# A change to a kernel

A Trainium2 kernel in Tile for eight cores. Each change is traced through the code before it is run; then its result is given, and at the end why.

## The inputs

From the reference program:

~~~python
D_MODEL = 1024
BATCH = 1
SEQ = 512
DEPTH = 2
GRID_W = 64
CTX_LEN = 256
N_MIXERS = 2
N_RWKV = (DEPTH + 1) // 2
N_GLA = DEPTH // 2
NORM_EPS = 1e-6
RWKV_HEAD = 64
RWKV_HEADS = D_MODEL // RWKV_HEAD
DECAY_LORA = 64
ICLR_LORA = 64
GATE_LORA = 128
RWKV_GN_EPS = 64e-5
GLA_HEADS = 4
GLA_QK = D_MODEL // 2
GLA_DK = GLA_QK // GLA_HEADS
GLA_DV = D_MODEL // GLA_HEADS
GLA_GATE_RANK = 16
GLA_GATE_NORM = 16.0
GLA_CHUNK = 64
GLA_CONV_CH = 2 * GLA_QK + D_MODEL
GLA_IN = GLA_CONV_CH + D_MODEL + 2 * GLA_GATE_RANK
CONV_K = 3
PEER_HEADS = 8
N_KEYS = 128
N_EXPERTS = N_KEYS * N_KEYS
PEER_QDIM = 256
PEER_TOPK = 16
PEER_BLOCK = 128
kernel_name = "hybrid_rwkv7_gla_peer_dit"
~~~

The reference program's inputs, by name, type and shape, before any split over the cores:

~~~text
x: bfloat16 [1, 512, 1024]
c: bfloat16 [1, 1024]
ctx: bfloat16 [1, 256, 1024]
c_ctx: bfloat16 [1024]
ada_w: bfloat16 [2, 1024, 6144]
ada_b: bfloat16 [2, 6144]
norm_mix: bfloat16 [2, 1024]
norm_ffn: bfloat16 [2, 1024]
rw_mix: bfloat16 [1, 6, 1024]
rw_w_rkv: bfloat16 [1, 3, 1024, 1024]
rw_w0: bfloat16 [1, 2, 1024]
rw_w1: bfloat16 [1, 2, 1024, 64]
rw_w2: bfloat16 [1, 2, 64, 1024]
rw_a0: bfloat16 [1, 2, 1024]
rw_a1: bfloat16 [1, 2, 1024, 64]
rw_a2: bfloat16 [1, 2, 64, 1024]
rw_g1: bfloat16 [1, 1024, 128]
rw_g2: bfloat16 [1, 128, 1024]
rw_k_k: bfloat16 [1, 1024]
rw_k_a: bfloat16 [1, 1024]
rw_r_k: bfloat16 [1, 16, 64]
rw_ln_w: bfloat16 [1, 1024]
rw_ln_b: bfloat16 [1, 1024]
rw_w_o: bfloat16 [1, 1024, 1024]
gla_w_in: bfloat16 [1, 1024, 3104]
gla_conv: bfloat16 [1, 3, 3, 1, 2048]
gla_gk_up: bfloat16 [1, 2, 16, 512]
gla_gk_b: bfloat16 [1, 2, 512]
gla_head_norm: bfloat16 [1, 256]
gla_w_o: bfloat16 [1, 1024, 1024]
peer_wq: bfloat16 [2, 1024, 2048]
peer_keys: bfloat16 [2, 8, 2, 128, 128]
peer_u: bfloat16 [2, 16384, 1024]
peer_v: bfloat16 [2, 16384, 1024]
final_norm: bfloat16 [1024]
~~~

## The kernel

This version passes the check below. Parts that the changes do not touch are left out, as marked.

~~~python
import concourse.bass as bass
import concourse.tile as tile
from concourse import mybir
F = mybir.dt
ACT = mybir.ActivationFunctionType
ALU = mybir.AluOpType
AX = mybir.AxisListType
GRP = [list(range(8))]
ALL8 = ("core_a", "core_b", "hbm")
KB = 1024
def input_shard_spec():
    return {
        "ada_w": (None, None, ALL8),
        "ada_b": (None, ALL8),
        "rw_w2": (None, None, None, ALL8),
        "rw_a2": (None, None, None, ALL8),
        "rw_g2": (None, None, ALL8),
        "rw_w0": (None, None, ALL8),
        "rw_a0": (None, None, ALL8),
        "rw_k_k": (None, ALL8),
        "rw_k_a": (None, ALL8),
        "rw_r_k": (None, ALL8, None),
        "rw_ln_w": (None, ALL8),
# ... lines 24 to 29 stand in the diff
        self.tc, self.nc, self.ins, self.outs = tc, tc.nc, ins, outs
        self.big, self.per, self.psp = big, per, psp
        self.n = 0
        self.cc = 0
    def b(self, name, shape, dt, off):
        self.n += 1
        return self.big.tile(shape, dt, name=f"{name}_{self.n}", offset=int(off * KB))
    def p(self, name, shape, dt):
        self.n += 1
        return self.per.tile(shape, dt, name=f"{name}_{self.n}")
    def ps(self, shape, dt=F.float32):
        self.n += 1
        return self.psp.tile(shape, dt, name=f"ps_{self.n}", tag="ps")
# ... lines 43 to 46 left out
    def gather(self, dst, src, pat):
        tc = self.tc
        with tc.collective(replica_groups=GRP, shared_outs=[dst], sems=1) as cc:
            inc = cc.remote_dma_broadcast_einops(dst, src, remote_sem=cc.sems[0], repeat=pat)
            cc.wait_inc(cc.sems[0], inc, acquire=[dst])
    def a2a(self, dst, src, pat):
        tc = self.tc
        with tc.collective(replica_groups=GRP, shared_outs=[dst], sems=1) as cc:
            inc = cc.remote_dma_broadcast_einops(dst, src, remote_sem=cc.sems[0], rearrange=pat)
            cc.wait_inc(cc.sems[0], inc, acquire=[dst])
# ... lines 57 to 60 left out
        for _ in range(iters):
# ... lines 62 to 68 left out
        ps = self.ps([128, n])
# ... lines 70 to 82 left out
        self.idh = self.p("idh", [128, 128], F.float16)
        v.tensor_copy(self.idh[:], idf[:])
        self.idb = self.p("idb", [128, 128], F.bfloat16)
# ... lines 86 to 88 left out
        self.fi = self.p("fi", [128, 128], F.int32)
        g.iota(self.fi[:], [[1, 128]], base=0, channel_multiplier=0)
        self.ih = self.p("ih", [128, 128], F.float16)
# ... lines 92 to 102 left out
    def vectors(self):
        nc, I = self.nc, self.ins
# ... lines 105 to 123 left out
        pt = self.ps([128, 128], F.bfloat16)
# ... lines 125 to 137 left out
    def ada(self, l, off):
# ... lines 139 to 142 left out
        ps = self.ps([128, 12])
# ... lines 144 to 149 left out
        mod = self.p("mod", [128, 8, 12], F.float32)
        self.gather(mod[:], mine[:].rearrange("p j s -> p (j s)"), "R p f -> S p R f")
        self.mod[l] = mod[:].rearrange("p r (j s) -> p (r j) s", s=2)
    def modAB(self, l, kind, gcol):
        nc = self.nc
        A = self.p("modA", [128, 8, 2], F.float32)
# ... lines 156 to 159 left out
    def load_x(self):
        nc, I = self.nc, self.ins
# ... lines 162 to 171 left out
    def stage_in(self):
        nc, v = self.nc, self.nc.vector
        ps = self.ps([128, 8, 128], F.bfloat16)
# ... lines 175 to 178 left out
        xT = self.xT = self.p("xT", [128, 8, 96], F.float32)
# ... lines 180 to 185 left out
    def project0(self, wts):
        nc, v = self.nc, self.nc.vector
        A, B = self.modAB(0, 0, 16)
        xn = self.xn
        hP = self.b("hP", [128, 8, 100], F.float32, 143)
        for s, (lo, hi) in enumerate(((0, 66), (66, 100))):
# ... lines 192 to 198 left out
        for (o, n, c0) in ((0, 64, 1), (64, 32, 67)):
# ... lines 200 to 210 left out
        ps = self.ps([128, 3, 96])
# ... lines 212 to 221 left out
        src = self.b("rkvs", [128, 8, 3, 96], F.float16, 122.5)
        for q, j in enumerate((0, 2, 3)):
            for half in range(2):
                ps = self.ps([128, 4, 96])
                for s in range(4):
                    S = 4 * half + s
                    for k in range(8):
                        nc.tensor.matmul(ps[:, s, :], lhsT=wts[q][:, k, S * 128:S * 128 + 128], rhs=xj[j][:, k, :], start=k == 0, stop=k == 7)
                nc.scalar.copy(src[:, 4 * half:4 * half + 4, q, :], ps[:])
        rkv = self.rkv = self.b("rkvr", [128, 8, 288], F.float16, 113)
        self.a2a(rkv[:], src[:].rearrange("p s q t -> p s (q t)"), "R p S f -> S p R f")
    def rwkv_masks(self):
        nc, v, g = self.nc, self.nc.vector, self.nc.gpsimd
        pi = self.b("pi", [128, 128], F.int32, 176)
        g.iota(pi[:], [[0, 128]], base=0, channel_multiplier=1)
        self.mk, self.lvl = [], []
        xo = self.b("xo", [128, 128], F.int32, 176.5)
# ... lines 239 to 245 stand in the diff
            self.mk.append(m)
        self.mg = []
        for d in range(2):
            m = self.p(f"mg{d}", [128, 128], F.uint16)
            v.scalar_tensor_tensor(m[:], xo[:], 64.0, self.mk[d][:, 1, :], ALU.is_lt, ALU.mult)
            self.mg.append(m)
        for d in range(2):
            neg = self.b(f"neg{d}", [128, 128], F.float32, 178 + 0.5 * d)
            v.tensor_scalar(neg[:], self.mk[1 - d][:, 0, :], -1.0, None, ALU.mult)
            lv = self.b(f"lvl{d}", [128, 7, 128], F.float16, 16 + 1.75 * d)
            for j in range(7):
                v.scalar_tensor_tensor(ge[:, 0, :], xo[:], float(1 << j), neg[:], ALU.is_ge, ALU.mult)
                v.scalar_tensor_tensor(ge[:, 1, :], xo[:], float(2 << j), neg[:], ALU.is_ge, ALU.mult)
                v.tensor_tensor(ge[:, 0, :], ge[:, 0, :], ge[:, 1, :], ALU.subtract)
                if j:
                    v.tensor_tensor(lv[:, j, :], ge[:, 0, :], self.idf[:], ALU.add)
                else:
                    v.tensor_copy(lv[:, j, :], ge[:, 0, :])
            self.lvl.append(lv)
        self.MKLB = self.b("MKLB", [128, 24, 512], F.float16, 127)
        self.Lm = self.b("Lm", [128, 24, 128], F.float16, 151)
        self.ABD = self.b("ABD", [128, 12, 128], F.float16, 157)
        self.SBD = self.b("SBD", [128, 12, 128], F.float16, 160)
    def rwkv_zero(self):
# ... lines 270 to 276 stand in the diff
        v.memset(self.bd[:], 0.0)
        v.memset(self.bd[0:64, 0:1], 1.0)
# ... lines 279 to 289 stand in the diff
                nc.tensor.transpose(ps[0:12, i, :], bt[:, 3 * q + i, :], self.idf[:])
            v.tensor_copy(self.E[:, 3 * q:3 * q + 3, :], ps[0:12, 0:3, :])
    def rwkv(self):
# ... lines 293 to 301 left out
        R, Kt, V = (self.b(nm, [128, 768], F.float16, 166 + 1.5 * q) for q, nm in enumerate("rkv"))
        for q, t in enumerate((R, Kt, V)):
# ... lines 304 to 309 left out
        ps = self.ps([128, 12])
# ... lines 311 to 315 left out
        pt = self.ps([12, 128])
# ... lines 317 to 330 left out
        half = self.p("half", [128, 4], F.float32)
# ... lines 332 to 338 left out
        for d in range(2):
# ... lines 340 to 392 left out
            for q, srcv in enumerate((qk[:, :, 0, :], ki[:], bi[:])):
                t = self.b(f"u{d}{q}", [128, 6, 128], F.float16, 175 + 1.5 * q if d == 0 else 179.5 + 1.5 * q)
                (g if q == 2 else v).tensor_tensor(t[:], srcv.bitcast(F.float32), esb, ALU.mult)
                outs3.append(t)
            tmd = []
            for q, t in enumerate(outs3):
                pt = self.ps([128, 6, 128], F.float16)
                for i in range(6):
                    nc.tensor.transpose(pt[:, i, :], t[:, i, :], self.idh[:])
                if q == 0:
                    for h in range(2):
                        n0 = h * 12 + d * 6
                        s.copy(KV[:, n0:n0 + 6, 0:64], pt[:, :, h * 64:h * 64 + 64])
                else:
                    m = self.b(f"tm{d}{q}", [128, 6, 128], F.float16, 121 + 3 * d + 1.5 * (q - 1))
                    s.copy(m[:], pt[:])
# ... lines 409 to 414 stand in the diff
                n0 = h * 12 + d * 6
                for i in range(6):
                    ps = self.ps([128, 512])
                    rhs = QK[d][hs, i, :, :].rearrange("p a b -> p (a b)")
# ... lines 419 to 424 stand in the diff
                        nc.tensor.matmul(ps[:, i, :], lhsT=QK[d][hs, 3 * q + i, 0, :], rhs=BI[d][hs, 3 * q + i, :], start=True, stop=True)
                    v.copy_predicated(Lm[:, n0 + 3 * q:n0 + 3 * q + 3, :], self.mk[1 - d][:, 0, :].unsqueeze(1).to_broadcast([128, 3, 128]), ps[:])
        T = self.b("T", [128, 24, 128], F.float16, 64)
        TT = self.b("TT", [128, 24, 128], F.float16, 70)
        X = self.b("X", [128, 24, 128], F.float16, 76)
        bc = lambda ap, n: ap.unsqueeze(1).to_broadcast([128, n, 128])
        for h in range(2):
            for d in range(2):
# ... lines 433 to 435 left out
                v.tensor_tensor(T[:, sl, :], T[:, sl, :], bc(self.idh[:], 6), ALU.add)
                v.tensor_tensor(TT[:, sl, :], MKLB[:, sl, 256:384], bc(self.lvl[1 - d][:, 0, :], 6), ALU.mult)
                v.tensor_tensor(TT[:, sl, :], TT[:, sl, :], bc(self.idh[:], 6), ALU.add)
# ... lines 439 to 498 left out
        S = self.b("S", [128, 12, 64], F.float32, 94)
        S16 = self.b("S16", [128, 12, 64], F.float16, 97)
        order = [[0, 1, 2, 3, 4, 5], [1, 0, 5, 4, 3, 2]]
        for step in range(5):
            for d in range(2):
                a_, b_ = 6 * d + order[d][step], 6 * d + order[d][step + 1]
# ... lines 505 to 515 left out
        wg = self.b("wg", [128, 6, 128], F.float32, 101.5)
# ... lines 517 to 558 left out
        st = self.b("st", [128, 4, 12], F.float32, 67)
# ... lines 560 to 572 left out
        for i in range(6):
            nc.tensor.transpose(pz[:, i, :], z16[:, i, :], self.idh[:])
        zs = self.b("zs", [128, 8, 96], F.float16, 73)
        s.copy(zs[:, :, 64:96], pz[:, 0:2, :].rearrange("p i (o t) -> p (i o) t", t=32))
        v.tensor_copy(zs[:, :, 0:64], pz[:, 2:6, :].rearrange("p i (o t) -> p (i o) t", t=64))
        zr = self.b("zr", [128, 8, 96], F.float16, 75)
        self.a2a(zr[:], zs[:], "R p S f -> S p R f")
        self.out_proj(zr, self.wo, 96, 0)
    def out_proj(self, zr, wo, n, l):
        nc, v = self.nc, self.nc.vector
        m2 = self.mod[l][:, 16:24, :]
        for q in range(2):
            ps = self.ps([128, 4, n])
# ... lines 586 to 600 stand in the diff
        self.code = self.p("code", [128, 54], F.int32)
# ... lines 602 to 638 stand in the diff
        rs = self.rstd_cols(self.xT[:, :, 0:n], n, off, off + 3)
        xn = self.b("xn2", [128, 8, n], F.float32, off)
        h = self.b("h2", [128, 8, n], F.float16, off + 4.5)
        v.tensor_tensor(xn[:], self.xT[:, :, 0:n], rs[:].unsqueeze(1).to_broadcast([128, 8, n]), ALU.mult)
        for s_, (lo, hi) in enumerate(((0, 64), (64, 96))):
            if lo >= n:
                continue
# ... lines 646 to 784 stand in the diff
        e.dma_start(wg[:, :, 256:384], re(W[:, bass.ds(pid * 128 + 1024, 128)]))
# ... lines 786 to 798 stand in the diff
        pt = self.ps([128, 32], F.bfloat16)
        nc.tensor.transpose(pt[:, 0:30], G[:, :], self.idb[0:30, 0:30])
        gv = self.gv = self.p("gv", [128, 30], F.float32)
        v.tensor_copy(gv[:], pt[:, 0:30])
        half = self.p("gvh", [128, 28], F.float32)
# ... lines 804 to 820 stand in the diff
            g.memset(t[:].rearrange("p a b -> p (a b)").bitcast(F.int32), 0)
            zl.append(t)
            if i:
                t = self.b(f"zc{i}", [128, 258], F.float16, 136 + 0.75 * i)
                g.memset(t[:].bitcast(F.int32), 0)
            zc.append(t)
        def proj(c0, m, lat):
            n, o, w = (512, 0, 64) if lat else (256, 64, 32)
            ps = self.ps([m, 8, w])
            for k in range(8):
                nc.tensor.matmul(ps[:], lhsT=wg[:, k, c0:c0 + m], rhs=hA[:, :, k, o:o + w], start=k == 0, stop=k == 7)
            return ps
        lr = self.b("lr", [32, 768], F.float16, 138.5)
        s.copy(lr[:, 256:768].rearrange("p (a b) -> p a b", a=8), proj(512, 32, True)[:])
        s.copy(lr[:, 0:256].rearrange("p (a b) -> p a b", a=8), proj(512, 32, False)[:])
# ... lines 836 to 841 left out
        src = self.b("osg", [128, 8, 2, 64], F.float16, 140)
        pg = proj(384, 128, True)
        tg = self.b("tgg", [128, 512], F.float32, 142)
# ... lines 845 to 862 stand in the diff
            for t in range(9):
                a, b_ = t // 3, t % 3
                nc.tensor.matmul(ps[:], lhsT=self.dg[:, 9 * i + t, :], rhs=zl[i][:, a:a + 8, b_:b_ + 64], start=t == 0, stop=t == 8)
            pf = ps[:].rearrange("p a b -> p (a b)")
            o = outs[i]
            s.activation(o[:, 256:768], pf, ACT.Tanh)
            v.scalar_tensor_tensor(o[:, 256:768], o[:, 256:768], 1.0, pf, ALU.add, ALU.mult)
            if i:
                ps = self.ps([128, 256])
                for t in range(3):
                    nc.tensor.matmul(ps[:], lhsT=self.dg[:, 9 * i + 3 + t, :], rhs=zc[i][:, t:t + 256], start=t == 0, stop=t == 2)
                s.activation(o[:, 0:256], ps[:], ACT.Tanh)
                v.scalar_tensor_tensor(o[:, 0:256], o[:, 0:256], 1.0, ps[:], ALU.add, ALU.mult)
        v16 = self.b("v16g", [128, 768], F.float16, 165)
        v.tensor_copy(v16[:], vv[:])
        Vt = self.b("Vtg", [128, 6, 128], F.float16, 166.5)
        pt = self.ps([128, 6, 128], F.float16)
# ... lines 880 to 882 left out
        rst = self.b("rst64", [128, 768], F.float32, 168)
# ... lines 884 to 890 left out
        for d in range(2):
# ... lines 892 to 901 left out
            s.activation(E1[:], Dl, ACT.Exp, scale=1.0 / 16)
            s.activation(Dl, Dl, ACT.Exp, scale=-1.0 / 16)
# ... lines 904 to 910 left out
                nc.tensor.matmul(ps[:, i, :], lhsT=kd[:, i * 128:i * 128 + 128], rhs=qd[:, i * 128:i * 128 + 128], start=True, stop=True)
            v.copy_predicated(AT[:, d, :, :], self.mg[d][:].unsqueeze(1).to_broadcast([128, 4, 128]), ps[:])
# ... lines 913 to 923 stand in the diff
            qdec.append(qe)
            kt = self.b(f"kt{d}", [128, 6, 128], F.float16, 132 + 1.5 * d)
            pt = self.ps([128, 6, 128], F.float16)
            for i in range(6):
                nc.tensor.transpose(pt[:, i, :], k16[:, i * 128:i * 128 + 128], self.idh[:])
            s.copy(kt[:], pt[:])
            S = Sst[d]
            for z, ch in enumerate(order[d]):
                if z >= 4:
                    if True:
# ... lines 934 to 939 stand in the diff
                nx = S[:, (z + 1) % 2, :]
                if z == 0:
                    v.tensor_copy(nx, ps[:])
                else:
                    v.scalar_tensor_tensor(nx, S[:, z % 2, :], dl[:, ch:ch + 1], ps[:], ALU.mult, ALU.add)
        po = self.ps([128, 4, 128])
        for i in range(4):
            mm = []
            for d in range(2):
                mm.append((po[:, i, :], Vt[:, 2 + i, :], AT[:, d, i, :]))
# ... lines 950 to 960 left out
        ps = self.ps([128, 4, 64])
        for hh in range(4):
# ... lines 963 to 981 left out
        ps = self.ps([128, 4, 128], F.bfloat16)
# ... lines 983 to 992 left out
def kernel(tc, ins, outs):
    nc = tc.nc
    with tc.sbuf_pool(name="per", bufs=1) as per, tc.sbuf_pool(name="big", bufs=1) as big, tc.psum_pool(name="psp", bufs=8) as psp:
        k = K(tc, ins, outs, big, per, psp)
        k.mod = {}
# ... lines 998 to 1020 left out
        nc.scalar.dma_start(lrow[:, 0:128], ins["rw_ln_w"][:, :])
        nc.scalar.dma_start(lrow[:, 128:256], ins["rw_ln_b"][:, :])
# ... lines 1023 to 1026 left out
        onesb = k.p("onesb", [1, 128], F.bfloat16)
        nc.vector.memset(onesb[:], 1.0)
        ps = k.ps([128, 256])
        nc.tensor.matmul(ps[:], lhsT=onesb[:], rhs=lrow[:], start=True, stop=True)
        k.lnr = k.p("lnr", [128, 2, 128], F.float32)
        nc.vector.tensor_copy(k.lnr[:].rearrange("p a b -> p (a b)"), ps[:])
        hid = k.hida[:].rearrange("p r (q t) -> p r q t", q=3)
# ... lines 1034 to 1052 stand in the diff
~~~

## The check

Each version is built for the chip and then run in the instruction-level simulator with its race detector on. The run must end, and the outputs must be finite and agree with the reference within bounds. A version can fail by a data race, a semaphore race, a deadlock, NaN or inf, wrong values, a read of memory that it has not written, or a refusal by the build. The simulator fills memory that was never written with NaN and refuses most reads of bytes that still belong to an earlier tile. Tile gives a tile its slot at its first write; tiles of one tag take their slots in the order in which the code first writes them, while other ready work may be reordered; a deadlock over slots is found when the kernel is built.

## Change 1, to the kernel above

~~~diff
--- before.py
+++ after.py
@@ -24,6 +24,8 @@
         "rw_ln_b": (None, ALL8),
         "peer_u": (None, ALL8, None),
         "peer_v": (None, ALL8, None),
+        "peer_wq": (None, None, ALL8),
+        "peer_keys": (None, ALL8, None, None, None),
     }
 class K:
     def __init__(self, tc, ins, outs, big, per, psp):
@@ -239,7 +241,7 @@
         v.tensor_tensor(xo[:], pi[:], self.fi[:], ALU.bitwise_xor)
         ge = self.b("ge", [128, 2, 128], F.float32, 177)
         for d in range(2):
-            m = self.b(f"mk{d}", [128, 4, 128], F.uint16, 28 + d)
+            m = self.b(f"mk{d}", [128, 4, 128], F.uint16, 19.5 + d)
             st, inc = (ALU.is_lt, ALU.is_le) if d == 0 else (ALU.is_gt, ALU.is_ge)
             for q in range(4):
                 v.tensor_tensor(m[:, q, :], pi[:], self.fi[:], (st, inc)[q % 2])
@@ -270,7 +272,7 @@
         nc, v, g = self.nc, self.nc.vector, self.nc.gpsimd
         for t in (self.MKLB, self.Lm, self.ABD, self.SBD):
             g.memset(t[:].rearrange("p a b -> p (a b)").bitcast(F.int32), 0)
-        self.rst = self.b("rst", [128, 768], F.float32, 22)
+        self.rst = self.b("rst", [128, 768], F.float32, 21.5)
         v.memset(self.rst[:], 1.0)
         v.memset(self.rst[:].rearrange("p (a b) -> p a b", a=6)[:, :, 0:1], 0.0)
         self.bd = self.p("hsel", [128, 2], F.float32)
@@ -279,11 +281,11 @@
         v.memset(self.bd[64:128, 1:2], 1.0)
         self.bdr = self.p("hselr", [128, 2], F.float32r)
         v.tensor_copy(self.bdr[:], self.bd[:])
-        bt = self.b("bdx", [128, 6, 12], F.float32, 30)
+        bt = self.p("bdx", [128, 6, 12], F.float32)
         v.memset(bt[:], 0.0)
         for i in range(6):
             v.tensor_copy(bt[:, i, 2 * i:2 * i + 2], self.bd[:])
-        self.E = self.b("E", [12, 6, 128], F.float32, 25)
+        self.E = self.b("E", [12, 6, 128], F.float32, 24.5)
         for q in range(2):
             ps = self.ps([128, 4, 128])
             for i in range(3):
@@ -409,6 +411,7 @@
                     tmd.append(m)
             QK.append(qk), KI.append(ki), BI.append(bi), Rd.append(rd), tm.append(tmd)
         MKLB, Lm = self.MKLB, self.Lm
+        ujobs = self.u_jobs(0, (163.0, 25.0))
         for h in range(2):
             hs = slice(64 * h, 64 * h + 64)
             for d in range(2):
@@ -419,6 +422,8 @@
                     nc.tensor.matmul(ps[:, 0:256], lhsT=KI[d][hs, i, :], rhs=rhs, start=True, stop=True)
                     nc.tensor.matmul(ps[:, 256:512], lhsT=BI[d][hs, i, :], rhs=rhs, start=True, stop=True)
                     v.copy_predicated(MKLB[:, n0 + i, :], self.mk[d][:].rearrange("p a b -> p (a b)"), ps[:])
+                    if ujobs and i % 3:
+                        ujobs.pop(0)()
                 for q in range(2):
                     ps = self.ps([128, 3, 128])
                     for i in range(3):
@@ -586,15 +591,15 @@
             for o in range(4):
                 for k in range(8):
                     nc.tensor.matmul(ps[:, o, :], lhsT=wo[:, k, (4 * q + o) * 128:(4 * q + o) * 128 + 128], rhs=zr[:, k, :], start=k == 0, stop=k == 7)
-            self.resid(ps, m2, q, n)
-    def resid(self, ps, m, q, n):
+            self.resid(ps, m2, q, 0, n)
+    def resid(self, ps, m, q, c0, n):
         nc, v = self.nc, self.nc.vector
-        t = self.b("rsd", [128, 4, n], F.float32, 78)
+        t = self.b("rsd", [128, 4, n], F.float32, 182.5)
         for s_, (lo, hi) in enumerate(((0, 64), (64, 96))):
-            if lo >= n:
-                continue
-            v.tensor_tensor(t[:, :, lo:hi], ps[:, :, lo:hi], m[:, 4 * q:4 * q + 4, s_:s_ + 1].to_broadcast([128, 4, hi - lo]), ALU.mult)
-        x = self.xT[:, 4 * q:4 * q + 4, 0:n]
+            lo, hi = max(lo - c0, 0), min(hi - c0, n)
+            if lo < hi:
+                v.tensor_tensor(t[:, :, lo:hi], ps[:, :, lo:hi], m[:, 4 * q:4 * q + 4, s_:s_ + 1].to_broadcast([128, 4, hi - lo]), ALU.mult)
+        x = self.xT[:, 4 * q:4 * q + 4, c0:c0 + n]
         v.tensor_tensor(x, x, t[:], ALU.add)
     def peer_consts(self):
         nc, v, g = self.nc, self.nc.vector, self.nc.gpsimd
@@ -602,37 +607,47 @@
         self.rects = ((0, 1, 16, 0), (1, 1, 8, 16), (2, 2, 5, 24), (4, 4, 3, 34), (8, 8, 1, 46))
         for a0, na, nb, off in self.rects:
             g.iota(self.code[:, off:off + na * nb].rearrange("p (a b) -> p a b", a=na), [[16, na], [1, nb]], base=16 * a0, channel_multiplier=0)
+        sel = self.sel = self.p("sel", [48, 3, 240], F.float16)
+        v.memset(sel[:], 0.0)
+        for e in range(3):
+            g.affine_select(sel[:, e, 112:128], sel[:, e, 112:128], [[-1, 16]], ALU.not_equal, 1.0, base=-16 * e, channel_multiplier=1)
         self.ia = self.p("ia", [128, 16, 16], F.float16)
         v.tensor_copy(self.ia[:], self.ih[:, 0:16].unsqueeze(2).to_broadcast([128, 16, 16]))
-    def peer_load(self, l):
+    def wq_load(self, l, off):
+        nc, v, I = self.nc, self.nc.vector, self.ins
+        w = self.b("wqh", [128, 8, 256], F.bfloat16, off)
+        nc.sync.dma_start(w[:], I["peer_wq"][l].rearrange("(k p) e -> p k e", p=128))
+        kn = self.p("keysn", [128, 2, 128], F.bfloat16)
+        nc.sync.dma_start(kn[:], I["peer_keys"][l, 0].rearrange("e n c -> n e c"))
+        kT = self.p("kT", [128, 2, 128], F.bfloat16)
+        self.wq[l], self.kT[l] = w, kT
+        def finish():
+            ps = self.ps([128, 2, 128], F.bfloat16)
+            for e in range(2):
+                nc.tensor.transpose(ps[:, e, :], kn[:, e, :], self.idb[:])
+            v.tensor_copy(kT[:], ps[:])
+        return finish
+    def u_jobs(self, l, slots):
         nc, v, s = self.nc, self.nc.vector, self.nc.scalar
-        I = self.ins
-        kn = self.b("keysn", [128, 16, 128], F.bfloat16, 176)
-        nc.sync.dma_start(kn[:], I["peer_keys"][l].rearrange("h p n c -> n (h p) c"))
-        wq = self.wq = self.b("wq", [128, 8, 2048], F.bfloat16, 0)
-        for q in range(4):
-            nc.sync.dma_start(wq[:, 2 * q:2 * q + 2, :], I["peer_wq"][l, 256 * q:256 * q + 256, :].rearrange("(k p) e -> p k e", p=128))
-        kT = self.kT = self.b("kT", [128, 16, 128], F.bfloat16, 180)
-        for q in range(2):
+        uT = self.uT = self.b("uT", [128, 8, 16, 128], F.bfloat16, 32)
+        st = {}
+        def load(i):
+            if i < 16:
+                st[i] = self.b("ust", [128, 1024], F.bfloat16, slots[i % len(slots)])
+                nc.sync.dma_start(st[i][:], self.ins["peer_u"][l, 128 * i:128 * i + 128, :])
+        def job(i, eng):
             ps = self.ps([128, 8, 128], F.bfloat16)
-            for i in range(8):
-                nc.tensor.transpose(ps[:, i, :], kn[:, 8 * q + i, :], self.idb[:])
-            s.copy(kT[:, 8 * q:8 * q + 8, :], ps[:])
-        uT = self.uT = self.b("uT", [128, 8, 16, 128], F.bfloat16, 32)
-        for q in range(4):
-            st = self.b("ust", [128, 4, 1024], F.bfloat16, 64 + 8 * q)
-            nc.sync.dma_start(st[:], I["peer_u"][l, 512 * q:512 * q + 512, :].rearrange("(i p) d -> p i d", p=128))
-            for i in range(4):
-                ps = self.ps([128, 8, 128], F.bfloat16)
-                for k in range(8):
-                    nc.tensor.transpose(ps[:, k, :], st[:, i, k * 128:k * 128 + 128], self.idb[:])
-                if i % 2:
-                    s.copy(uT[:, :, 4 * q + i, :], ps[:])
-                else:
-                    v.tensor_copy(uT[:, :, 4 * q + i, :], ps[:])
+            for k in range(8):
+                nc.tensor.transpose(ps[:, k, :], st[i][:, k * 128:k * 128 + 128], self.idb[:])
+            (s.copy if eng == 0 else v.tensor_copy)(uT[:, :, i, :], ps[:])
+            load(i + len(slots))
+        for i in range(len(slots)):
+            load(i)
+        return [lambda eng=0, i=i: job(i, eng) for i in range(16)]
+    def v_load(self, l):
         self.vw = self.b("vw", [128, 16, 1024], F.bfloat16, 64)
         for q in range(4):
-            nc.sync.dma_start(self.vw[:, 4 * q:4 * q + 4, :], I["peer_v"][l, 512 * q:512 * q + 512, :].rearrange("(i p) d -> p i d", p=128))
+            self.nc.sync.dma_start(self.vw[:, 4 * q:4 * q + 4, :], self.ins["peer_v"][l, 512 * q:512 * q + 512, :].rearrange("(i p) d -> p i d", p=128))
     def norm_h(self, l, kind, gcol, n, off):
         nc, v = self.nc, self.nc.vector
         A, B = self.modAB(l, kind, gcol)
@@ -646,139 +661,164 @@
             v.tensor_tensor(xn[:, :, lo:hi], xn[:, :, lo:hi], A[:, :, s_:s_ + 1].to_broadcast([128, 8, hi - lo]), ALU.mult)
             v.tensor_tensor(h[:, :, lo:hi], xn[:, :, lo:hi], B[:, :, s_:s_ + 1].to_broadcast([128, 8, hi - lo]), ALU.add)
         return h
-    def route(self, h, n):
+    def peer(self, l, n, during_out=()):
         nc, v, s, g = self.nc, self.nc.vector, self.nc.scalar, self.nc.gpsimd
-        qT = self.b("qT", [128, 16, n], F.float16, 168)
-        for q in range(4):
-            ps = self.ps([128, 4, n])
+        h = self.norm_h(l, 3, 32 + 8 * l, n, 96)
+        hA = self.b("hA", [128, 8, 8, n], F.float16, 144)
+        self.gather(hA[:].rearrange("p r k t -> p r (k t)"), h[:].rearrange("p k t -> p (k t)"), "R p f -> S p R f")
+        nt, nb, nh = 8 * n, 8 * n // 128, n // 2
+        per = 4 if n == 96 else 8
+        ng, w = 8 // per, per * n
+        qT = self.b("qT", [128, 2, nt], F.float16, 168)
+        for q in range(ng):
+            for e in range(2):
+                ps = self.ps([128, per, n])
+                for k in range(8):
+                    nc.tensor.matmul(ps[:], lhsT=self.wq[l][:, k, e * 128:e * 128 + 128], rhs=hA[:, per * q:per * q + per, k, :], start=k == 0, stop=k == 7)
+                (s.copy if e else v.tensor_copy)(qT[:, e, w * q:w * q + w], ps[:].rearrange("p a b -> p (a b)"))
+        act = self.b("act", [128, 16, 2, 8, nh], F.float16, 96)
+        def act_job(il, q):
+            ps = self.ps([128, per, n])
+            for k in range(8):
+                nc.tensor.matmul(ps[:], lhsT=self.uT[:, k, il, :], rhs=hA[:, per * q:per * q + per, k, :], start=k == 0, stop=k == 7)
+            s.activation(act[:, il, :, per * q:per * q + per, :].rearrange("p f r t -> p r f t"),
+                         ps[:].rearrange("p r (f t) -> p r f t", f=2), ACT.Gelu)
+        jobs = [lambda il=il, q=q: act_job(il, q) for il in range(16) for q in range(ng)]
+        def fill(m):
+            for _ in range(m):
+                if jobs:
+                    jobs.pop(0)()
+        sp = self.b("spk", [128, nb * 2, 128], F.int32, 120)
+        v16 = self.b("v16", [128, nb, 2, 16], F.float32, 127)
+        for b2 in range(nb // 2):
+            ps = self.ps([128, 4, 128])
             for i in range(4):
-                for k in range(8):
-                    c0 = (4 * q + i) * 128
-                    nc.tensor.matmul(ps[:, i, :], lhsT=self.wq[:, k, c0:c0 + 128], rhs=h[:, k, :], start=k == 0, stop=k == 7)
-            s.copy(qT[:, 4 * q:4 * q + 4, :], ps[:])
-        sp = self.b("spk", [n, 16, 128], F.int32, 120)
-        v16 = self.b("v16", [n, 16, 16], F.float32, 129)
-        for q in range(4):
-            ps = self.ps([n, 4, 128])
-            for i in range(4):
-                nc.tensor.matmul(ps[:, i, :], lhsT=qT[:, 4 * q + i, :], rhs=self.kT[:, 4 * q + i, :], start=True, stop=True)
-            v.scalar_tensor_tensor(sp[:, 4 * q:4 * q + 4, :], ps[:].bitcast(F.int32), -128, self.fi[0:n].unsqueeze(1).to_broadcast([n, 4, 128]),
+                b_, e = 2 * b2 + i // 2, i % 2
+                nc.tensor.matmul(ps[:, i, :], lhsT=qT[:, e, b_ * 128:b_ * 128 + 128], rhs=self.kT[l][:, e, :], start=True, stop=True)
+            v.scalar_tensor_tensor(sp[:, 4 * b2:4 * b2 + 4, :], ps[:].bitcast(F.int32), -128, self.fi[:].unsqueeze(1).to_broadcast([128, 4, 128]),
                                    ALU.bitwise_and, ALU.bitwise_or)
-            for i in range(4 * q, 4 * q + 4):
+            for i in range(4 * b2, 4 * b2 + 4):
                 src = sp[:, i, :].bitcast(F.float32)
-                w = self.b("mrw", [n, 128], F.float32, 128 + 0.5 * (i % 2))
-                v.max(v16[:, i, 0:8], src)
-                v.match_replace(w[:], v16[:, i, 0:8], src, -3.0e38)
-                v.max(v16[:, i, 8:16], w[:])
-        v4 = v16[:].rearrange("p (h e) a -> p h e a", e=2)
-        cand = self.b("cand", [n, 8, 54], F.float32, 130)
-        for a0, na, nb, off in self.rects:
-            v.tensor_tensor(cand[:, :, off:off + na * nb].rearrange("p h (a b) -> p h a b", a=na),
-                            v4[:, :, 0, a0:a0 + na].unsqueeze(3).to_broadcast([n, 8, na, nb]),
-                            v4[:, :, 1, 0:nb].unsqueeze(2).to_broadcast([n, 8, na, nb]), ALU.add)
+                wk = self.b("mrw", [128, 128], F.float32, 128 + 0.5 * (i % 2))
+                dst = v16[:, i // 2, i % 2, :]
+                v.max(dst[:, 0:8], src)
+                v.match_replace(wk[:], dst[:, 0:8], src, -3.0e38)
+                v.max(dst[:, 8:16], wk[:])
+        fill(ng * 5)
+        cand = self.b("cand", [128, nb, 54], F.float32, 130)
+        for a0, na, nbb, off in self.rects:
+            v.tensor_tensor(cand[:, :, off:off + na * nbb].rearrange("p h (a b) -> p h a b", a=na),
+                            v16[:, :, 0, a0:a0 + na].unsqueeze(3).to_broadcast([128, nb, na, nbb]),
+                            v16[:, :, 1, 0:nbb].unsqueeze(2).to_broadcast([128, nb, na, nbb]), ALU.add)
         ci = cand[:].bitcast(F.int32)
-        v.scalar_tensor_tensor(ci, ci, -256, self.code[0:n].unsqueeze(1).to_broadcast([n, 8, 54]), ALU.bitwise_and, ALU.bitwise_or)
-        ii = self.b("ii", [n, 256], F.int32, 134)
-        v.tensor_scalar(ii[:], v16[:].rearrange("p a b -> p (a b)").bitcast(F.int32), 127, None, ALU.bitwise_and)
-        ih = self.b("ih2", [n, 8, 2, 16], F.float16, 135)
+        v.scalar_tensor_tensor(ci, ci, -256, self.code[:].unsqueeze(1).to_broadcast([128, nb, 54]), ALU.bitwise_and, ALU.bitwise_or)
+        ii = self.b("ii", [128, nb * 32], F.int32, 134)
+        v.tensor_scalar(ii[:], v16[:].rearrange("p h e a -> p (h e a)").bitcast(F.int32), 127, None, ALU.bitwise_and)
+        ih = self.b("ih2", [128, nb, 2, 16], F.float16, 135)
         v.tensor_copy(ih[:].rearrange("p h e a -> p (h e a)"), ii[:])
         rep = []
         for e in range(2):
-            t = self.b(f"rep{e}", [n, 8, 16, 16], F.float16, 136 + 4 * e)
-            s.copy(t[:], ih[:, :, e, :].unsqueeze(3).to_broadcast([n, 8, 16, 16]))
+            t = self.b(f"rep{e}", [128, nb, 16, 16], F.float16, 136 + 3 * e)
+            s.copy(t[:], ih[:, :, e, :].unsqueeze(3).to_broadcast([128, nb, 16, 16]))
             rep.append(t)
-        c16 = self.b("c16", [n, 8, 16], F.float32, 132)
-        for hh in range(8):
-            w = self.b("mrc", [n, 54], F.float32, 128 + 0.5 * (hh % 2))
+        c16 = self.b("c16", [128, nb, 16], F.float32, 132)
+        for hh in range(nb):
+            wk = self.b("mrc", [128, 54], F.float32, 128 + 0.5 * (hh % 2))
             v.max(c16[:, hh, 0:8], cand[:, hh, :])
-            v.match_replace(w[:], c16[:, hh, 0:8], cand[:, hh, :], -3.0e38)
-            v.max(c16[:, hh, 8:16], w[:])
-        ex = self.b("ex", [n, 8, 16], F.float32, 132.5)
-        v.tensor_tensor(ex[:], c16[:], c16[:, :, 0:1].to_broadcast([n, 8, 16]), ALU.subtract)
-        s.activation(ex[:], ex[:], ACT.Exp)
-        sm = self.b("sm", [n, 2, 8], F.float32, 133)
-        g3 = self.b("g3", [n, 3, 128], F.float16, 133.25)
-        cd = self.b("cd", [n, 2, 128], F.int32, 134)
-        cf = self.b("cf", [n, 2, 128], F.float16, 135)
+            v.match_replace(wk[:], c16[:, hh, 0:8], cand[:, hh, :], -3.0e38)
+            v.max(c16[:, hh, 8:16], wk[:])
+        ex = self.b("ex", [128, 2, nb, 16], F.float32, 132.5)
+        v.tensor_tensor(ex[:, 0], c16[:], c16[:, :, 0:1].to_broadcast([128, nb, 16]), ALU.subtract)
+        s.activation(ex[:, 1], ex[:, 0], ACT.Tanh, scale=0.5)
+        fill(ng * 2)
+        sm = self.b("sm", [128, 2, nb], F.float32, 133.5)
+        g3 = self.b("g3", [128, nb, 3, 16], F.float16, 133.625)
+        cd = self.b("cd", [128, 2, nb * 16], F.int32, 134.25)
+        cf = self.b("cf", [128, 2, nb * 16], F.float16, 135.5)
         cc = c16[:].rearrange("p a b -> p (a b)").bitcast(F.int32)
         v.tensor_scalar(cd[:, 0, :], cc, 255, 4, ALU.bitwise_and, ALU.logical_shift_right)
         v.tensor_scalar(cd[:, 1, :], cc, 15, None, ALU.bitwise_and)
         v.tensor_copy(cf[:], cd[:])
         for e in range(2):
-            eq = self.b(f"eq{e}", [n, 8, 16, 16], F.float16, 120 + 4 * e)
-            v.tensor_tensor(eq[:], cf[:, e, :].rearrange("p (h j) -> p h j", h=8).unsqueeze(2).to_broadcast([n, 8, 16, 16]),
-                            self.ia[0:n].unsqueeze(1).to_broadcast([n, 8, 16, 16]), ALU.is_equal)
+            eq = self.b(f"eq{e}", [128, nb, 16, 16], F.float16, 120 + 3 * e)
+            v.tensor_tensor(eq[:], cf[:, e, :].rearrange("p (h j) -> p h j", h=nb).unsqueeze(2).to_broadcast([128, nb, 16, 16]),
+                            self.ia[:].unsqueeze(1).to_broadcast([128, nb, 16, 16]), ALU.is_equal)
             v.tensor_tensor(eq[:], eq[:], rep[e][:], ALU.mult)
-            for w in (8, 4, 2):
-                v.tensor_tensor(eq[:, :, 0:w, :], eq[:, :, 0:w, :], eq[:, :, w:2 * w, :], ALU.add)
-            v.tensor_tensor(g3[:, e, :].rearrange("p (h j) -> p h j", h=8), eq[:, :, 0, :], eq[:, :, 1, :], ALU.add)
-        v.tensor_reduce(sm[:, 0, :], ex[:], AX.X, ALU.add)
+            for wd in (8, 4, 2):
+                v.tensor_tensor(eq[:, :, 0:wd, :], eq[:, :, 0:wd, :], eq[:, :, wd:2 * wd, :], ALU.add)
+            v.tensor_tensor(g3[:, :, e, :], eq[:, :, 0, :], eq[:, :, 1, :], ALU.add)
+        v.tensor_scalar(ex[:, 0], ex[:, 1], -1.0, 1.0, ALU.mult, ALU.add)
+        v.reciprocal(ex[:, 0], ex[:, 0])
+        v.scalar_tensor_tensor(ex[:, 0], ex[:, 1], 1.0, ex[:, 0], ALU.add, ALU.mult)
+        v.tensor_reduce(sm[:, 0, :], ex[:, 0], AX.X, ALU.add)
         v.reciprocal(sm[:, 1, :], sm[:, 0, :])
-        v.tensor_tensor(g3[:, 2, :].rearrange("p (h j) -> p h j", h=8), ex[:], sm[:, 1, :].unsqueeze(2).to_broadcast([n, 8, 16]), ALU.mult)
-        pt = self.ps([128, 3, 128], F.float16)
+        v.tensor_tensor(g3[:, :, 2, :], ex[:, 0], sm[:, 1, :].unsqueeze(2).to_broadcast([128, nb, 16]), ALU.mult)
+        fill(ng * 2)
+        pt = self.ps([48, nb, 128], F.float16)
+        for b_ in range(nb):
+            nc.tensor.transpose(pt[:, b_, :], g3[:, b_].rearrange("p e j -> p (e j)"), self.idh[:])
+        rs_ = self.b("rts", [48, nt], F.float16, 175)
+        rr = self.b("rtr", [48, 8, n], F.float16, 177)
+        v.tensor_copy(rs_[:], pt[:].rearrange("p a b -> p (a b)"))
+        self.a2a(rr[:], rs_[:].rearrange("p (o t) -> p o t", o=8), "R p S f -> S p R f")
+        fill(ng)
+        pg = self.ps([128, 3, n])
         for e in range(3):
-            nc.tensor.transpose(pt[:, e, 0:n], g3[:, e, :], self.idh[0:n, 0:n])
+            for hh in range(8):
+                nc.tensor.matmul(pg[:, e, :], lhsT=self.sel[:, e, 112 - 16 * hh:240 - 16 * hh], rhs=rr[:, hh, :], start=hh == 0, stop=hh == 7)
         gT = self.b("gT", [128, 3, n], F.float32, 173)
-        v.tensor_copy(gT[:], pt[:, :, 0:n])
-        return gT
-    def peer(self, l, n):
-        nc, v, s, g = self.nc, self.nc.vector, self.nc.scalar, self.nc.gpsimd
-        h = self.norm_h(l, 3, 32 + 8 * l, n, 96)
-        hA = self.b("hA", [128, 8, 8, n], F.float16, 144)
-        self.gather(hA[:].rearrange("p r k t -> p r (k t)"), h[:].rearrange("p k t -> p (k t)"), "R p f -> S p R f")
-        gT = self.route(h, n)
-        Gs = self.b("Gs", [128, 8, 16, n], F.float16, 0)
-        for c in range(n // 8):
-            A = self.b("ohA", [128, 8, 128], F.float16, 156 + 4 * (c % 3))
-            B = self.b("ohB", [128, 8, 128], F.float16, 158 + 4 * (c % 3))
-            for t in range(8):
-                tt = 8 * c + t
-                v.tensor_scalar(A[:, t, :], self.ih[:], gT[:, 0, tt:tt + 1], None, ALU.is_equal)
-                v.tensor_scalar(B[:, t, :], self.ih[:], gT[:, 1, tt:tt + 1], gT[:, 2, tt:tt + 1], ALU.is_equal, ALU.mult)
+        v.tensor_copy(gT[:], pg[:])
+        Gr = []
+        for hf in range(2):
+            Gs = self.b(f"Gs{hf}", [128, 8, 16, nh], F.float16, 12 * hf)
+            for c in range(nh // 8):
+                A = self.b("ohA", [128, 8, 128], F.float16, 156 + 4 * (c % 3))
+                B = self.b("ohB", [128, 8, 128], F.float16, 158 + 4 * (c % 3))
+                for t in range(8):
+                    tt = nh * hf + 8 * c + t
+                    v.tensor_scalar(A[:, t, :], self.ih[:], gT[:, 0, tt:tt + 1], None, ALU.is_equal)
+                    v.tensor_scalar(B[:, t, :], self.ih[:], gT[:, 1, tt:tt + 1], gT[:, 2, tt:tt + 1], ALU.is_equal, ALU.mult)
+                fill(1)
+                for q in range(2):
+                    ps = self.ps([128, 4, 128])
+                    for t in range(4):
+                        nc.tensor.matmul(ps[:, t, :], lhsT=B[:, 4 * q + t, :], rhs=A[:, 4 * q + t, :], start=True, stop=True)
+                    t0 = 8 * c + 4 * q
+                    s.copy(Gs[:, :, :, t0:t0 + 4], ps[:].rearrange("p t (o l) -> p o l t", o=8))
+            gr = self.b(f"Gr{hf}", [128, 8, 16, nh], F.float16, 120 + 12 * hf)
+            self.a2a(gr[:].rearrange("p r l t -> p r (l t)"), Gs[:].rearrange("p o l t -> p o (l t)"), "R p S f -> S p R f")
+            Gr.append(gr)
+        fill(99)
+        extra = list(during_out)
+        wd = 8 * nh
+        orc = []
+        for hf in range(2):
+            for il in range(16):
+                v.tensor_tensor(act[:, il, hf], act[:, il, hf], Gr[hf][:, :, il, :], ALU.mult)
+            os_ = self.b(f"os{hf}", [128, 8, 8, nh], F.float16, 6 * hf)
+            for dt in range(8):
+                ps = self.ps([128, 8, nh])
+                for il in range(16):
+                    nc.tensor.matmul(ps[:].rearrange("p a b -> p (a b)"), lhsT=self.vw[:, il, dt * 128:dt * 128 + 128], rhs=act[:, il, hf].rearrange("p a b -> p (a b)"), start=il == 0, stop=il == 15)
+                (s.copy if dt % 2 else v.tensor_copy)(os_[:, :, dt, :], ps[:])
+                if hf == 0 and extra:
+                    extra.pop(0)()
+            oc = self.b(f"orc{hf}", [128, 8, 8, nh], F.float16, 12 + 6 * hf)
+            self.a2a(oc[:].rearrange("p r k t -> p r (k t)"), os_[:].rearrange("p o k t -> p o (k t)"), "R p S f -> S p R f")
+            orc.append(oc)
+        for hf in range(2):
             for q in range(2):
-                ps = self.ps([128, 4, 128])
-                for t in range(4):
-                    nc.tensor.matmul(ps[:, t, :], lhsT=B[:, 4 * q + t, :], rhs=A[:, 4 * q + t, :], start=True, stop=True)
-                t0 = 8 * c + 4 * q
-                s.copy(Gs[:, :, :, t0:t0 + 4], ps[:].rearrange("p t (o l) -> p o l t", o=8))
-        Gr = self.b("Gr", [128, 8, 16, n], F.float16, 120)
-        self.a2a(Gr[:].rearrange("p r l t -> p r (l t)"), Gs[:].rearrange("p o l t -> p o (l t)"), "R p S f -> S p R f")
-        act = self.b("act", [128, 16, 8 * n], F.float16, 96)
-        w = 4 * n if n == 96 else 8 * n
-        per = 4 if n == 96 else 8
-        for il in range(16):
-            for q in range(8 // per):
-                ps = self.ps([128, per, n])
-                for k in range(8):
-                    nc.tensor.matmul(ps[:], lhsT=self.uT[:, k, il, :], rhs=hA[:, per * q:per * q + per, k, :], start=k == 0, stop=k == 7)
-                s.activation(act[:, il, w * q:w * q + w], ps[:].rearrange("p a b -> p (a b)"), ACT.Gelu)
-        for il in range(16):
-            a3 = act[:, il, :].rearrange("p (r t) -> p r t", r=8)
-            v.tensor_tensor(a3, a3, Gr[:, :, il, :], ALU.mult)
-        os_ = self.b("os", [128, 8, 8, n], F.float16, 120)
-        for dt in range(8):
-            for q in range(8 // per):
-                ps = self.ps([128, per, n])
-                for il in range(16):
-                    nc.tensor.matmul(ps[:].rearrange("p a b -> p (a b)"), lhsT=self.vw[:, il, dt * 128:dt * 128 + 128], rhs=act[:, il, w * q:w * q + w], start=il == 0, stop=il == 15)
-                if (dt + q) % 2:
-                    s.copy(os_[:, per * q:per * q + per, dt, :], ps[:])
-                else:
-                    v.tensor_copy(os_[:, per * q:per * q + per, dt, :], ps[:])
-        orc = self.b("orc", [128, 8, 8, n], F.float16, 132)
-        self.a2a(orc[:].rearrange("p r k t -> p r (k t)"), os_[:].rearrange("p o k t -> p o (k t)"), "R p S f -> S p R f")
-        for q in range(2):
-            ps = self.ps([128, 4, n])
-            for r in range(8):
-                nc.tensor.matmul(ps[:], lhsT=self.idh[:], rhs=orc[:, r, 4 * q:4 * q + 4, :], start=r == 0, stop=r == 7)
-            self.resid(ps, self.mod[l][:, 40:48, :], q, n)
+                ps = self.ps([128, 4, nh])
+                for r in range(8):
+                    nc.tensor.matmul(ps[:], lhsT=self.idh[:], rhs=orc[hf][:, r, 4 * q:4 * q + 4, :], start=r == 0, stop=r == 7)
+                self.resid(ps, self.mod[l][:, 40:48, :], q, nh * hf, nh)
     def gla_load(self):
         nc, v, I = self.nc, self.nc.vector, self.ins
         e = nc.gpsimd
         pid = e.partition_id()
         hd = (pid // 2) * 128
         W = I["gla_w_in"][0]
-        wg = self.wg = self.b("wgla", [128, 8, 544], F.bfloat16, 96)
+        wg = self.wg = self.b("wgla", [128, 8, 544], F.bfloat16, 144)
         re = lambda ap: ap.rearrange("(k p) e -> p k e", p=128)
         e.dma_start(wg[:, :, 0:128], re(W[:, bass.ds(hd, 128)]))
         e.dma_start(wg[:, :, 128:256], re(W[:, bass.ds(hd + 512, 128)]))
@@ -786,13 +826,13 @@
         e.dma_start(wg[:, :, 384:512], re(W[:, bass.ds(pid * 128 + 2048, 128)]))
         e.dma_start(wg[:, :, 512:544], re(W[:, 3072:3104]))
         C = I["gla_conv"][0].rearrange("a b o c -> (a b o) c")
-        G = self.b("grows", [30, 128], F.bfloat16, 105)
+        G = self.b("grows", [30, 128], F.bfloat16, 152.5)
         e.dma_start(G[0:9, :], C[:, bass.ds(hd, 128)])
         e.dma_start(G[9:18, :], C[:, bass.ds(hd + 512, 128)])
         e.dma_start(G[18:27, :], C[:, bass.ds(pid * 128 + 1024, 128)])
         e.dma_start(G[27:29, :], I["gla_gk_b"][0][:, bass.ds(hd, 128)])
         e.dma_start(G[29:30, :], I["gla_head_norm"][:, bass.ds((pid % 2) * 128, 128)])
-        gk = self.gk = self.b("gku", [32, 2, 128], F.bfloat16, 105.5)
+        gk = self.gk = self.b("gku", [32, 2, 128], F.bfloat16, 153)
         v.memset(gk[:], 0.0)
         for d in range(2):
             e.dma_start(gk[16 * d:16 * d + 16, d, :], I["gla_gk_up"][0, d][:, bass.ds(hd, 128)])
@@ -804,17 +844,22 @@
         v.tensor_scalar(half[:, 0:27], gv[:, 0:27], 0.5, None, ALU.mult)
         v.tensor_scalar(half[:, 27:28], gv[:, 29:30], 0.5, None, ALU.mult)
         self.hn2 = half[:, 27:28]
-        dg = self.dg = self.b("diag", [128, 27, 128], F.float16, 106)
-        for i in range(27):
-            v.tensor_scalar(dg[:, i, :], self.idh[:], half[:, i:i + 1], None, ALU.mult)
+        self.dg = self.b("diag", [128, 27, 128], F.float16, 156)
+        self.ghalf = half
+    def gla_diag(self, lo, hi):
+        for i in range(lo, hi):
+            self.nc.vector.tensor_scalar(self.dg[:, i, :], self.idh[:], self.ghalf[:, i:i + 1], None, ALU.mult)
+    def gla_wo(self):
         self.wo1 = self.b("wo1", [128, 8, 1024], F.bfloat16, 0)
-        nc.sync.dma_start(self.wo1[:], I["gla_w_o"][0].rearrange("(k p) e -> p k e", p=128))
-    def gla(self):
+        self.nc.sync.dma_start(self.wo1[:], self.ins["gla_w_o"][0].rearrange("(k p) e -> p k e", p=128))
+    def gla(self, uj):
         nc, v, s, g = self.nc, self.nc.vector, self.nc.scalar, self.nc.gpsimd
         h = self.norm_h(1, 0, 24, 96, 113)
         hA = self.b("hAg", [128, 8, 8, 96], F.float16, 120)
         self.gather(hA[:].rearrange("p r k t -> p r (k t)"), h[:].rearrange("p k t -> p (k t)"), "R p f -> S p R f")
         wg = self.wg
+        for _ in range(4):
+            uj.pop(0)(1)
         zl, zc = [], []
         for i in range(3):
             t = self.b(f"zl{i}", [128, 10, 66], F.float16, 132 + 1.5 * i)
@@ -845,18 +890,20 @@
         s.activation(tg[:], pg[:].rearrange("p a b -> p (a b)"), ACT.Tanh, scale=0.5)
         v.scalar_tensor_tensor(tg[:], tg[:], 1.0, pg[:].rearrange("p a b -> p (a b)"), ALU.add, ALU.mult)
         v.tensor_scalar(src[:, :, 1, :], tg[:].rearrange("p (a b) -> p a b", a=8), self.hn2, None, ALU.mult)
-        pre = self.b("pre", [128, 2, 768], F.float32, 144)
+        pre = self.b("pre", [128, 2, 768], F.float32, 96)
         for d in range(2):
             for n0, n in ((0, 256), (256, 512)):
                 ps = self.ps([128, n])
                 nc.tensor.matmul(ps[:], lhsT=self.gk[:, d, :], rhs=lr[:, n0:n0 + n], start=True, stop=True)
                 s.activation(pre[:, d, n0:n0 + n], ps[:], ACT.Identity, bias=self.gv[:, 27 + d:28 + d])
-        la = self.b("la", [128, 2, 768], F.float32, 150)
+        la = self.b("la", [128, 2, 768], F.float32, 102)
         s.activation(la[:], pre[:], ACT.Abs)
         s.activation(la[:], la[:], ACT.Exp, scale=-1.0)
         s.activation(la[:], la[:], ACT.Ln, bias=1.0)
         v.scalar_tensor_tensor(la[:], pre[:], 0.0, la[:], ALU.min, ALU.subtract)
-        q, k, vv = (self.b(nm, [128, 768], F.float32, 156 + 3 * i) for i, nm in enumerate("qkv"))
+        for _ in range(4):
+            uj.pop(0)()
+        q, k, vv = (self.b(nm, [128, 768], F.float32, 108 + 3 * i) for i, nm in enumerate("qkv"))
         outs = [q, k, vv]
         for i in (1, 2, 0):
             ps = self.ps([128, 8, 64])
@@ -913,11 +960,11 @@
             ke = self.b(f"ke{d}", [128, 12, 64], F.float32, 146)
             v.tensor_tensor(ke[:], last.to_broadcast([128, 12, 64]), c3, ALU.subtract)
             s.activation(ke[:], ke[:], ACT.Exp, scale=1.0 / 16)
-            k16 = self.b(f"k16{d}", [128, 768], F.float16, 113 + 1.5 * d)
+            k16 = self.b(f"k16{d}", [128, 768], F.float16, 96 + 1.5 * d)
             v.tensor_tensor(k16[:], k[:], ke[:].rearrange("p a b -> p (a b)"), ALU.mult)
             dl = self.p("dl", [128, 12], F.float32)
             s.activation(dl[:].unsqueeze(2), last, ACT.Exp, scale=1.0 / 16)
-            eq = self.b(f"eqd{d}", [128, 512], F.float32, 116 + 2 * d)
+            eq = self.b(f"eqd{d}", [128, 512], F.float32, (99, 117)[d])
             s.activation(eq[:], c[:, 256:768], ACT.Exp, scale=1.0 / 16)
             qe = self.b(f"qe{d}", [128, 512], F.float16, 140 + 40 + d)
             v.scalar_tensor_tensor(qe[:], q[:, 256:768], sc, eq[:], ALU.mult, ALU.mult)
@@ -934,6 +981,8 @@
                         s.copy(S16[:, d, ch - 4, :], S[:, z % 2, :])
                 if z == 11:
                     break
+                if z % 2 and uj:
+                    uj.pop(0)()
                 r0 = 64 * (ch % 2)
                 ps = self.ps([128, 128])
                 nc.tensor.matmul(ps[:], lhsT=kt[r0:r0 + 64, ch // 2, :], rhs=Vt[r0:r0 + 64, ch // 2, :], start=True, stop=True)
@@ -1034,19 +1083,27 @@
         k.hg = k.p("hg", [128, 6, 128], F.float16)
         nc.gpsimd.tensor_copy(k.hg[:, 0:2, :].rearrange("p i (o t) -> p (i o) t", t=32), hid[:, :, 2, 64:96])
         nc.gpsimd.tensor_copy(k.hg[:, 2:6, :].rearrange("p i (o t) -> p (i o) t", t=64), hid[:, :, 2, 0:64])
+        k.wq, k.kT = {}, {}
+        kfin = [k.wq_load(0, 28)]
         k.wo = k.b("wo", [128, 8, 1024], F.bfloat16, 0)
         nc.sync.dma_start(k.wo[:], ins["rw_w_o"][0].rearrange("(k p) e -> p k e", p=128))
         k.rwkv()
         k.dump("dbg_x1", k.xT[:], [128, 8, 96], F.float32)
         k.peer_consts()
-        k.peer_load(0)
+        kfin.append(k.wq_load(1, 24))
+        k.v_load(0)
+        for f in kfin:
+            f()
         k.ada(1, 96)
-        k.peer(0, 96)
+        k.peer(0, 96, [k.gla_load] + [lambda i=i: k.gla_diag(9 * i, 9 * i + 9) for i in range(3)])
         k.dump("dbg_x2", k.xT[:], [128, 8, 96], F.float32)
-        k.gla_load()
-        k.gla()
+        k.gla_wo()
+        uj = k.u_jobs(1, (16, 18, 20, 22))
+        k.v_load(1)
+        k.gla(uj)
+        for j in uj:
+            j()
         k.dump("dbg_x3", k.xT[:], [128, 8, 96], F.float32)
-        k.peer_load(1)
         k.peer(1, 64)
         k.dump("dbg_x4", k.xT[:], [128, 8, 96], F.float32)
         k.final()
~~~

### Trace

1. The hunks in order.
 - Shard spec: `peer_wq` split on its last axis (2048/8 = 256 per core), `peer_keys` on heads (one per core).
 - `mk{d}` moves from 28+d to 19.5+d; `rst` from 22 to 21.5; `bdx` moves to pool `per`; `E` from 25 to 24.5.
 - `rwkv` creates `ujobs` with staging at 163 and 25, and pops jobs in the MKLB loop.
 - `resid` gains `c0`; `rsd` moves from 78 to 182.5.
 - `peer_consts` adds `sel`. `peer_load` becomes `wq_load`, `u_jobs`, `v_load`.
 - `route` is folded into `peer` and routes one head for all 8n tokens, with an extra a2a.
 - `gla_load` moves to 144..183; `gla_diag` and `gla_wo` are split out. `gla` moves `pre`, `la`, q/k/v, `k16`, `eqd`, and pops jobs.
 - `kernel` has the new call order.

2. Low-memory layout during `rwkv`. `wo` is 8·1024·2 = 16 KiB at 0..16. `lvl0` is 7·128·2 = 1.75 KiB at 16..17.75, `lvl1` reaches 19.5. `mk` is 4·128·2 = 1 KiB: 19.5..20.5 and 20.5..21.5. `rst` is 3 KiB: 21.5..24.5. `E` is 6·128·4 = 3 KiB: 24.5..27.5. `wqh` is 8·256·2 = 4 KiB: 28..32. `uT` is 32 KiB: 32..64. T, TT and X begin at 64. These abut with no overlap.

3. Does staging at 25 hit `E`, which covers 24.5..27.5? `ust` is 2 KiB, so 25..27 lies inside `E`. Tile orders the overlap through tile release if `E` is read only before. `E` is a 12-row head expansion for the normalisation, whose `pt = self.ps([12, 128])` stands before the d loop; whether `E` has a later reader is in unprinted lines. Staging at 163 covers 163..165; `SBD` at 160 is 12·128·2 = 3 KiB, to 163, and R begins at 166. That one touches none of the tiles printed for `rwkv`.

4. Is the `uT` range 32..64 free at its first write, inside the MKLB loop? QK, KI, BI and Rd live there or elsewhere in left-out lines. The printed offsets include `u` at 175..184, `tm` at 121..127, MKLB 127..151, Lm 151..157, ABD 157..160, T/TT/X 64..82, S 94..98.5, `wg` 101.5, `st` 67. The earlier version wrote `uT` after `rwkv`, so it gives no evidence. The deciding lines are left out.

5. Job count in `rwkv`. `if ujobs and i % 3` pops for i = 1, 2, 4, 5: four per (h, d), four pairs, 16 jobs. All 16 are consumed. Job 0 uses slot 163, then `load(2)` writes 163 after the transposes of `st[0]`. The PSUM tile is 8·128·2 = 2 KiB bf16, one bank. Transpose output bf16 equals the input. The default `eng=0` picks `s.copy`. The pops come after the `copy_predicated` of `ps`, so a slot is never needed out of order.

6. `bdx` in `per` has 72 fp32 per partition, small. `rsd` is 4·96·4 = 1.5 KiB at 182.5..184 for n = 96; in `peer`, nh = 48 gives 0.75 KiB.

7. `resid` bounds. `out_proj` passes c0 = 0, n = 96: ranges (0,64) and (64,96). In `peer(0)`, hf = 1 has c0 = 48, n = 48: (0,16) and (16,48). hf = 0 gives (0,48) and, for the second, lo = 64, hi = 48, skipped. For `peer(1, 64)`, hf = 1: (0,32), and the second has lo = 32, hi = 32, skipped. All columns are written.

8. `sel` is [48, 3, 240]. The affine value is p − 16e − j, not_equal keeps the zero and otherwise fills 1.0, so column 112+j is one where p = 16e + j. The slice 112−16hh : 240−16hh puts that at output row 16hh + j. For hh = 7 it is 0:128, for hh = 0 it is 112:240. Each group sums eight heads into 128 rows. K = 48, legal. fp16 operands agree, and index values below 128 are exact in fp16.

9. `wq_load` layouts. `I["peer_keys"][l, 0]` after the shard is [2, 128, 128], giving n e c; correct. `kn` and `kT` carry the same names in `per` for both layers, but `p` appends a counter, so each is distinct. `wq_load(1, 24)` writes 24..28 after `rwkv`; `E` and `ust` at 25 are finished. `kfin` runs after `v_load`. Layer 0's `wqh` at 28 survives until `peer(0)`. Does layer 1's, at 24..28, survive until `peer(1)`?

10. Layout in `peer(0)`, n = 96. `h2` and `xn2` are at 96; hA is 8·8·96·2 = 12 KiB: 144..156. qT is 2·768·2 = 3 KiB: 168..171. `act` is 16·768·2 = 24 KiB: 96..120. `spk` is 12·128·4 = 6 KiB: 120..126; `v16` is 6·32·4 = 0.75 KiB: 127..127.75; `mrw` 128..129; `cand` 6·54·4 = 1296 B from 130; `ii` 0.75 KiB at 134; `ih2` 384 B at 135; `rep` 3 KiB each: 136..142; `eq` 120..126. `c16` is 384 B at 132; `ex` 768 B: 132.5..133.25; `sm` at 133.5 is 48 B; `g3` 576 B: 133.625..134.1875; `cd` 768 B: 134.25..135; `cf` 384 B at 135.5..135.875. `g3` overlaps `ii` at 134, which `ih2` has consumed by then; the order is by code.

11. `Gs` halves are 8·16·48·2 = 12 KiB at 0..12 and 12..24; `wqh` layer 1 starts at 24. `Gr` is 120..132 and 132..144, next to hA at 144. `ohA`/`ohB` span 156..168. `gT` is 1152 B: 173..174.125; `rts` 175..176.5; `rtr` 177..178.5. `os` 0..6 and 6..12, `orc` 12..18 and 18..24. `wqh` at 24 is intact.

12. nh in `peer(1, 64)` is 32, so `act_job` rearranges r (f t) with f = 2 and per = 8; bank 512 fp32, exact. nb = 4, nt = 512, fill counts use ng = 1. `pt` is [48, nb, 128] fp16: 6·256 = 1.5 KiB, one bank. Token order: nt runs r-major, t-minor, and `rts` splits by o = 8, matching core. The a2a then gives each core [48, 8 heads, n]. Consistent with `gT`.

13. Softmax through tanh. With d = c − max ≤ 0 and th = tanh(d/2), e^d = (1+th)/(1−th). The denominator lies in [1, 2], so no division by zero. It is an identity; small exps lose absolute accuracy only near 1e-7. `ex[:, 0]` indexing leaves [128, nb, 16], matching.

14. `gla_load` in `during_out` is popped at dt = 0 of hf = 0. `wgla` is 8·544·2 = 8.5 KiB: 144..152.5, over hA, whose last readers are the act jobs finished by `fill(99)`. `grows` at 152.5..152.75, `gku` 153..153.5, `diag` 27·256 B = 6.75 KiB: 156..162.75, over finished one-hots. Then three `gla_diag` calls cover 0..27. Four extras fit in eight dt trips.

15. `gla` buffers. `wo1` covers 0..16; staging 16, 18, 20, 22 reaches 24; `wqh` at 24..28 survives. `v_load(1)` at 64..96 waits for layer 0's matmuls. `pre` 96..102, `la` 102..108, q/k/v 108..117; `norm_h` at 113 ends before q/k/v, and its h at 117.5..119 is consumed by the gather. `eqd1` is at 117..119, `eqd0` at 99..101, `k16` at 96..99, all after `pre` and `la`. But Dl or `c` may alias `la`; 102..108 is untouched by them.

16. `zl` at 132..138 and `lr` at 138.5..140, `osg` 140..142, `tgg` 142..144: `wgla` at 144 is not hit. `ke` at 146 covers 3 KiB of `wgla`, dead by then; `v16g` 165 lies above `diag`. `kt` 132..135. Jobs: 4 + 4 = 8 popped, then z odd below 11 gives 1, 3, 5, 7, 9 per direction, 10 in two; `uj` guards emptiness, so the remaining 8 are used.

17. PSUM rotation: 8 slots with tag `ps`. In `gla`, `proj` results are consumed directly. At the state loop the pop precedes `ps` allocation, so its slot order is sequential. In `peer`, `pg` is allocated after `fill`, and `during_out` runs after the evacuating copy. No tile is held across eight later ones.

18. Forecast: no printed line fails. The riskiest new access is the early `uT`/`ust` write inside `rwkv`; the ordered tile tracking and the offsets 32..64 and 163..165 close the printed part, while the unprinted QK placement stays open. A pass is expected.

Verdict before the run: it passes the check (chance of passing: 72 in 100).

### Result

The version passed the check.

## Why change 1 passed

A near version read memory that it had not written, or went out of bounds:

~~~text
concourse.bass_interp.WorkerFailure: Worker process crashed during simulation: 1 (exit code 1)
Worker 1 raised RuntimeError: Attempt to read data for sbuf tensor rts_507_3122 (id: 228) accessed memory that's potentially conflicting with
- u00_129_861 (line 38, id: 110)
~~~

From that version to this one:

~~~diff
--- before.py
+++ after.py
@@ -758,7 +758,7 @@
         for b_ in range(nb):
             nc.tensor.transpose(pt[:, b_, :], g3[:, b_].rearrange("p e j -> p (e j)"), self.idh[:])
-        rs_ = self.b("rts", [128, nt], F.float16, 175)
-        rr = self.b("rtr", [128, 8, n], F.float16, 177)
-        v.tensor_copy(rs_[0:48, :], pt[:].rearrange("p a b -> p (a b)"))
+        rs_ = self.b("rts", [48, nt], F.float16, 175)
+        rr = self.b("rtr", [48, 8, n], F.float16, 177)
+        v.tensor_copy(rs_[:], pt[:].rearrange("p a b -> p (a b)"))
         self.a2a(rr[:], rs_[:].rearrange("p (o t) -> p o t", o=8), "R p S f -> S p R f")
         fill(ng)
@@ -766,5 +766,5 @@
         for e in range(3):
             for hh in range(8):
-                nc.tensor.matmul(pg[:, e, :], lhsT=self.sel[:, e, 112 - 16 * hh:240 - 16 * hh], rhs=rr[0:48, hh, :], start=hh == 0, stop=hh == 7)
+                nc.tensor.matmul(pg[:, e, :], lhsT=self.sel[:, e, 112 - 16 * hh:240 - 16 * hh], rhs=rr[:, hh, :], start=hh == 0, stop=hh == 7)
         gT = self.b("gT", [128, 3, n], F.float32, 173)
         v.tensor_copy(gT[:], pg[:])
~~~

The near version broke in the new exchange of the routing results. `u00` is written at 175 (6·128·2 = 1,536 B) and `rts` takes the same offset and length (nt·2 = 768·2 = 1,536 B). `self.a2a(rr[:], rs_[:]…)` reads every partition of `rs_`, so every partition needs a write first.

Here `rs_ = self.b("rts", [48, nt], F.float16, 175)` has exactly the 48 rows of `pt`, and `v.tensor_copy(rs_[:], pt[:]…)` fills them all. `pt` itself is full: each of the nb transposes of `g3[:, b_]` (3·16 = 48 columns) writes [48, 128].

The near version declared 128 rows and wrote `rs_[0:48, :]` only. Its a2a still read `rs_[:]`, so partitions 48 to 127 held bytes of `u00`; the message names just that pair, `rts` against `u00`. The deciding rule comes from the stated check and the message: most reads of bytes that still belong to an earlier tile are refused, and the a2a's read of `rs_[:]` is one. The receivers there used `rr[0:48, hh, :]`, so on a chip the stale rows would likely have been sent and ignored (not run).

The trace in hindsight. The forecast was right, but no step asked whether the a2a source `rts` is written on every partition it sends; steps 11 and 12 only give its size and the 48-row shape, which agrees.

Step 2, "These abut with no overlap": there is no overlap, but `E` ends at 27.5 and `wqh` begins at 28. Step 16, "`zl` at 132..138": each `zl` is 10·66·2 = 1,320 B, so the last ends near 136.3; the last `zc` (258·2 = 516 B from 137.5) ends 4 B past 138, still below `lr` at 138.5.

Step 1, "`gla_load` moves to 144..183": its printed tiles in `big` end with `diag` at 162.75, as step 14 counts. Step 10, "`h2` and `xn2` are at 96": only `xn2` is; `norm_h` places `h2` at off + 4.5, so 100.5..102. Step 12 gives `pt` as 6·256 B beside nb = 4: that is the size in `peer(0)`; in `peer(1, 64)` it is 4·256 B = 1 KiB, one bank either way.

Steps 3 and 4 (readers of `E`, placement of QK), step 15 (Dl and c) and step 17 (`po`) rest on left-out lines. The pass settles them for the simulator only; step 18 ranked the QK doubt as riskiest, and it was not the near failure.

To carry over. When a change adds an a2a, compare the partitions of its source tile with the partitions written before it, because the send reads the whole slice even if the receiver uses only some rows.
